# A change to a kernel

A Trainium2 kernel in raw Bass. Each change is traced through the code before it is run; then its result is given, and at the end why.

## The inputs

From the reference program:

~~~python
D_MODEL = 1024
BATCH = 1
SEQ = 256
DEPTH = 2
GRID_W = 64
CTX_LEN = 256
N_MOD = 9
NA_HEADS = 8
HEAD_DIM = 64
NA_WIDTH = NA_HEADS * HEAD_DIM
NA_KH = 8
NA_KW = 16
POOL_GROUPS = 4
POOL_CH = 128
POOL_WIDTH = POOL_GROUPS * POOL_CH
POOL_WINDOWS = (2, 4, 8, 16)
MIX_WIDTH = NA_WIDTH + POOL_WIDTH
IN_WIDTH = 3 * NA_WIDTH + POOL_WIDTH
D_FF = 2816
ROPE_THETA = 10000.0
ROPE_PAIRS = HEAD_DIM // 4
RMS_EPS = 1e-6
NEG_INF = -1e30
DEPTH_2 = 4
CHUNK = 64
N_MIXERS = 3
N_GLA = (DEPTH_2 + 2) // 3
N_MLA = (DEPTH_2 + 1) // 3
N_CONV = DEPTH_2 // 3
ALPHA = (2 * DEPTH_2) ** 0.25
BETA = (8 * DEPTH_2) ** -0.25
LN_EPS = 1e-5
PLE_DIM = 256
D_FF_2 = 4 * D_MODEL
MAX_OFFSET = 4096
GLA_HEADS = 4
GLA_DK = D_MODEL // 2 // GLA_HEADS
GLA_DV = D_MODEL // GLA_HEADS
GLA_GATE_RANK = 16
GLA_TAU = 16.0
GLA_HK = GLA_HEADS * GLA_DK
GLA_HV = GLA_HEADS * GLA_DV
GLA_SPLITS = [GLA_HK, 2 * GLA_HK, 2 * GLA_HK + GLA_HV, 2 * GLA_HK + GLA_HV + D_MODEL]
MLA_HEADS = 8
MLA_NOPE = 128
def setup_inputs(seed=0):
    out = dict(first_inputs(seed))
    for name, value in second_inputs(seed + 1).items():
        if name != "x":
            out[name + "_2"] = value
    return out
def setup_inputs(seed=0):
    import zlib
    import numpy as np
    out = dict(_drawn_inputs(seed))
    spreads = {}
    factors = {'b_mod': 3.867,
     'na_rpb': 8.0,
     'pool_scale': 3.437,
     'gla_b_gate_2': 7.887,
     'gla_norm_g_2': 8.0,
     'mla_q_norm_2': 8.0,
     'mla_kv_norm_2': 8.0}
    for name, (base, spread) in spreads.items():
        noise = np.random.default_rng([zlib.crc32(name.encode()), seed]).standard_normal(out[name].shape)
        drawn = base * np.exp(spread * noise) if base else spread * noise
        out[name] = __import__('jax').numpy.asarray(drawn.astype(out[name].dtype))
    for name, factor in factors.items():
        out[name] = (out[name] * factor).astype(out[name].dtype)
    return out
~~~

## The kernel

This version passes the check below. Parts that the changes do not touch are left out, as marked.

~~~python
from contextlib import ExitStack
import numpy as np
import concourse.bass as bass
from concourse import mybir
F32 = mybir.dt.float32
F32R = mybir.dt.float32r
I32 = mybir.dt.int32
ALU = mybir.AluOpType
ACT = mybir.ActivationFunctionType
AX = mybir.AxisListType
P = 128
D = 1024
DK = D // P
T = 256
TT = 2 * T
# ... lines 16 to 20 left out
GRID_W = 64
# ... lines 22 to 29 left out
GLA_HEADS, GLA_DK, GLA_DV, GLA_RANK, GLA_TAU = 4, 128, 256, 16, 16.0
# ... lines 31 to 34 left out
RAW, CUT = 4, 2
# ... lines 36 to 42 left out
        self.sem, self.n = sem, 0
# ... lines 44 to 51 left out
        self.rows = None
        self.lag = (0, 0)
        self.root = None
# ... lines 55 to 165 left out
def build(nc, A, out, upto=99):
    with ExitStack() as ctx:
        def sb(name, shape, dt=F32, scope=ctx):
            return scope.enter_context(nc.sbuf_tensor(name, shape, dt))
# ... lines 170 to 176 left out
        xt = sb("xt", [P, DK, TT])
# ... lines 178 to 192 left out
        picks = sb("picks", [P, 4, P])
        fac = sb("fac", [P, DK, 2])
# ... lines 195 to 197 left out
        banks = ctx.enter_context(nc.psum_tensor("bank", [P, 8, 512], F32))
        bank = [banks[:, i, :] for i in range(8)]
# ... lines 200 to 286 left out
        def walk(who, e):
# ... lines 288 to 318 left out
            def load(n, i, step, src, kt=DK, width=SC, view=None):
                if not sp:
                    return
                dst = w_raw[:, n % RAW, 0:kt, 0:width] if view is None else view(w_raw[:, n % RAW, :, :])
# ... lines 323 to 328 left out
                e.dma_start(dst, s).then_inc(landed[n % RAW], 16)
            def cut(m, i=None, step=0, halves=(0, 1)):
                if total and m >= total[0]:
                    return
                for half in halves:
# ... lines 334 to 341 left out
                    if dve:
                        e.wait_ge(S.hi_ready.sem, val(2 * m + half + 1, i, 2 * step))
                        e.tensor_tensor(lo, raw, hi.bitcast(F32), ALU.subtract).then_inc(S.lo_ready.sem, 1)
# ... lines 345 to 383 left out
            def mod_rows(i, j, per):
# ... lines 385 to 405 left out
                if dve:
# ... lines 407 to 409 left out
                    e.tensor_copy(at.rows[:, j % 2, :], b).then_inc(S.mod_rows.sem, 1)
# ... lines 411 to 504 left out
            def cut_hidden(i, p, per, n, base):
# ... lines 506 to 509 left out
                for m in range(2):
                    if dve:
                        e.wait_ge(S.hidden_hi.sem, val(base[1] + 2 * p + m + 1, i, 2 * per))
                        e.tensor_tensor(hidden_at(h_lo_f, p, m, i, per, n), tmp_y[:, m, 0:n],
                                        hidden_at(h_hi_f, p, m, i, per, n).bitcast(F32), ALU.subtract).then_inc(S.hidden_lo.sem, 1)
# ... lines 515 to 570 left out
            def to_z(n, add=False):
                def evict(i, p, per, used, b, ms):
                    for m in ms:
                        dst = part(z_f, (2 * p + m) * TT, i, 2 * per * TT, n)
                        if act and not add:
                            e.wait_ge(S.slot_used.sem, used(m))
                            e.activation(dst, b[m][:, 0:n], ACT.Copy).then_inc(S.act_evicted.sem, 1)
                        if dve and add:
                            e.wait_ge(S.slot_used.sem, used(m))
                            e.tensor_tensor(dst, dst, b[m][:, 0:n], ALU.add).then_inc(S.dve_evicted.sem, 1)
                return evict
            def copy_to(flat, width, n, scale=1.0, func=ACT.Copy):
                def evict(i, p, per, used, b, ms):
                    if act:
                        for m in ms:
                            e.wait_ge(S.slot_used.sem, used(m))
                            e.activation(part(flat, (2 * p + m) * width, i, 2 * per * width, n), b[m][:, 0:n],
                                         func, scale=scale).then_inc(S.act_evicted.sem, 1)
# ... lines 589 to 591 left out
            def token_major(w, first_col, slots, n, dst, between=None):
# ... lines 593 to 599 left out
                for s in range(slots):
# ... lines 601 to 620 left out
                    if dve:
                        e.wait_ge(S.slot_used.sem, 2 * nn + 2)
                        for t in range(tb):
                            e.tensor_copy(dst(t, s), bank[s % 2 * tb + t][:, 0:SC]).then_inc(S.dve_evicted.sem, 1)
# ... lines 625 to 628 left out
            def group_sums(dst, src, n, start, stop):
                w = n // 4
                for g in range(4):
                    mm = e.matmul(dst[32 * g:32 * g + 32, 0:w], ones[:, 0:32], src[:, g * w:g * w + w], start=start, stop=stop)
                mm.then_inc(S.pe.sem, 1)
# ... lines 634 to 640 stand in the diff
                    if act:
                        if k >= 2:
                            e.wait_ge(S.pe.sem, S.pe.n if after_pairs and k % 2 == 0 else S.pe.n - 1)
                        if ready:
                            e.wait_ge(ready[0].sem, ready[1])
# ... lines 646 to 654 left out
            def pair_sum(src, k, n, square, ready):
                pair = tmp_g[:, :, 0:n]
                if square:
                    if act:
# ... lines 659 to 661 left out
                        e.activation(pair, src(slice(k, k + 2)), ACT.Square).then_inc(S.act.sem, 1)
                    S.act.n += 1
                if dve:
# ... lines 665 to 670 left out
                    x, y = (pair[:, 0, :], pair[:, 1, :]) if square else (src(k), src(k + 1))
                    e.tensor_tensor(pair[:, 0, :], x, y, ALU.add).then_inc(S.dve.sem, 1)
                S.dve.n += 1
                if pe:
                    e.wait_ge(S.dve.sem, S.dve.n)
                    group_sums(bank[6], pair[:, 0, :], n, k == 0, False)
# ... lines 677 to 680 left out
            def z_sums(n, by, square):
                base = by.n
                def sums(p):
                    if 2 * p + 2 < DK:
                        pair_sum(lambda k: z[:, k, 0:n], 2 * p, n, square, (by, base + 2 * p + 2))
                        return
                    for m in range(2):
                        column_sum(lambda k: z[:, k, 0:n], 2 * p + m, DK, n, square, (by, base + 2 * p + m + 1), True)
                return sums
            def inverse_root(n, scale, eps, to=7):
                small = r_tmp[:, 0:n // 4]
                if act:
                    e.wait_ge(S.pe.sem, S.pe.n)
                    e.activation(small, bank[6][:, 0:n // 4], ACT.Sqrt, bias=stat[:, eps:eps + 1], scale=scale).then_inc(S.act.sem, 1)
                S.act.n += 1
                if dve:
                    e.wait_ge(S.act.sem, S.act.n)
                    e.reciprocal(small, small).then_inc(S.dve.sem, 1)
                S.dve.n += 1
                if pe:
                    e.wait_ge(S.dve.sem, S.dve.n)
                    spread(bank[to], small, n)
                S.pe.n += 1
                if dve:
                    e.wait_ge(S.pe.sem, S.pe.n)
                at.root = bank[to]
            def vec(name, row, n=1):
                return cols[:, COL[name] + row:COL[name] + row + n]
            def streams(n):
                return [(s, slice(s * T, s * T + T)) for s in range(n // T)]
            def fetch_table(func):
                if act:
                    e.activation(stat[:, 2:3], stat[:, 8:9], func)
            def factor(layer, g_row, chunk, add, times):
                if dve:
                    g = vec("norm_g", (layer * 6 + g_row) * DK, DK).unsqueeze(2).to_broadcast([P, DK, 2])
                    e.scalar_tensor_tensor(out=fac[:, :, :], in0=mod_vec(layer, chunk), scalar=add if add else times,
                                           in1=g, op0=ALU.add if add else ALU.mult, op1=ALU.mult).then_inc(S.dve.sem, 1)
                S.dve.n += 1
            def pre_sums(n, to=7):
                if at.x_ready:
                    for k in range(DK):
                        column_sum(lambda k: xt[:, k, 0:n], k, DK, n, True, (S.dve, at.x_ready[k]))
                else:
                    border()
                    column_sums(lambda k: xt[:, k, 0:n], DK, n, True)
                at.x_ready = None
                inverse_root(n, 1.0, 0, to)
            def pre_norm(layer, g_row, chunk, n, summed=False):
                if not summed:
                    pre_sums(n)
                elif act or dve:
                    e.wait_ge(S.mod_done.sem, S.mod_done.n)
                factor(layer, g_row, chunk + 1, 1.0, None)
                if dve:
                    e.wait_ge(S.dve.sem, S.dve.n)
                shift = mod_vec(layer, chunk)
                tiles = [(k, s, c) for k in range(DK) for s, c in streams(n)]
                lag = len(tiles) // DK + 1
                scaled, done = {}, {}
                for j in range(len(tiles) + lag):
                    if j < len(tiles):
                        k, s, c = tiles[j]
                        if dve:
                            e.scalar_tensor_tensor(out=z[:, k, c], in0=xt[:, k, c], scalar=fac[:, k, s:s + 1],
                                                   in1=at.root[:, c], op0=ALU.mult, op1=ALU.mult).then_inc(S.dve.sem, 1)
                        S.dve.n += 1
                        if act:
                            e.wait_ge(S.dve.sem, S.dve.n)
                            e.activation(a_hi[:, k, c], z[:, k, c], ACT.Identity, bias=shift[:, k, s:s + 1]).then_inc(S.act.sem, 1)
                        S.act.n += 1
                        scaled[j] = S.act.n
                    if j >= lag:
                        k, s, c = tiles[j - lag]
                        if dve:
                            e.wait_ge(S.act.sem, scaled[j - lag])
                            e.scalar_tensor_tensor(out=a_lo[:, k, c], in0=z[:, k, c], scalar=shift[:, k, s:s + 1],
                                                   in1=a_hi[:, k, c].bitcast(F32), op0=ALU.add,
                                                   op1=ALU.subtract).then_inc(S.dve.sem, 1)
# ... lines 760 to 762 left out
            def post_norm(layer, g_row, chunk, n, times):
                border()
                inverse_root(n, 1.0, 0)
                factor(layer, g_row, chunk, None, times)
                if dve:
                    e.wait_ge(S.dve.sem, S.dve.n)
                tiles = [(k, s, c) for k in range(DK) for s, c in streams(n)]
                base = S.dve.n
                for j in range(len(tiles) + 1):
                    if dve and j < len(tiles):
                        k, s, c = tiles[j]
                        e.scalar_tensor_tensor(out=z[:, k, c], in0=z[:, k, c], scalar=fac[:, k, s:s + 1],
                                               in1=at.root[:, c], op0=ALU.mult, op1=ALU.mult).then_inc(S.dve.sem, 1)
                    if dve and j:
                        k, s, c = tiles[j - 1]
                        e.wait_ge(S.dve.sem, base + max(2 * j - 2, 1))
                        e.tensor_tensor(xt[:, k, c], xt[:, k, c], z[:, k, c], ALU.add).then_inc(S.dve.sem, 1)
                S.dve.n += 2 * len(tiles)
                each = n // T
                at.x_ready = [min(base + 2 * ((k + 1) * each - 1) + 3, S.dve.n) for k in range(DK)]
            def hidden_ready(tiles):
# ... lines 784 to 787 left out
            def ffn(layer, f, n, mod_a, mod_down, mod_b, mod_down_b=0):
                pre_norm(layer, 4 * f, 6 * f, n, layer == 0 and f == 0)
                parts = [(0, 16), (16, FT - 16)] if n == TT else [(0, FT)]
# ... lines 791 to 806 left out
            def attention(pairs, keys, biased, bias, scores, values, p_buf, pt_buf, out_at, finish):
# ... lines 808 to 814 left out
                def score(u):
                    return banks[:, 2 * (u % 2):2 * (u % 2) + 2, 0:span(u)]
                def turned_bank(u):
                    return banks[:, 4:6, 0:span(u)]
# ... lines 819 to 828 left out
                for t in range(U + 3):
                    if pe:
# ... lines 831 to 841 left out
                        if 0 <= t - 2 < U:
                            u = t - 2
                            pair, q = u // 2, u % 2
                            e.wait_ge(S.turned.sem, b_turn + u + 1)
                            if q == 0 and pair >= 2:
                                e.wait_ge(S.o_lo_done.sem, b_lo + pair - 1)
                            blocks = span(u) // P
                            order = [(kb, m) for kb in range(blocks) for m in range(2)] if side_by_side else [(kb, m) for m in range(2) for kb in range(blocks)]
                            for kb, m in order:
                                rows, col = out_at(q, m)
                                mm = e.matmul(bank[6 + pair % 2][rows, col:col + P], values(pair, m, kb), pt_buf[:, u % 2, m, kb * P:kb * P + P],
                                              start=kb == 0, stop=kb == blocks - 1)
                            mm.then_inc(S.mixed.sem, 1)
                    if dve:
# ... lines 856 to 873 left out
                        if t >= 3 and (t - 3) % 2:
                            pair = (t - 3) // 2
                            e.wait_ge(S.o_hi_done.sem, b_hi + pair + 1)
                            e.tensor_tensor(finish(pair, a_lo), o_view(pair, side_by_side), finish(pair, a_hi).bitcast(F32),
                                            ALU.subtract).then_inc(S.o_lo_done.sem, 1)
                    if act:
# ... lines 880 to 889 left out
                        if t >= 3 and (t - 3) % 2:
                            pair = (t - 3) // 2
                            e.wait_ge(S.mixed.sem, b_mix + t - 2)
                            e.activation(finish(pair, a_hi), o_view(pair, side_by_side), ACT.Copy).then_inc(S.o_hi_done.sem, 1)
# ... lines 894 to 905 left out
            def o_view(pair, side_by_side):
                if side_by_side:
                    return bank[6 + pair % 2][:, 0:T]
                return bank[6 + pair % 2].rearrange("p (m t) -> p m t", t=T)
            def side_load(dst, src):
                if pool:
                    e.dma_start(dst, src).then_inc(side_sem, 16)
# ... lines 913 to 915 left out
            def begin():
                if pool:
                    e.memset(ones[:, :], 1.0 / D).then_inc(S.pool.sem, 1)
                    e.memset(picks[:, :, :], 0.0).then_inc(S.pool.sem, 1)
                    e.wait_ge(S.pool.sem, 2)
                    for g in range(4):
                        e.memset(picks[32 * g:32 * g + 1, g, :], 1.0).then_inc(S.pool.sem, 1)
# ... lines 923 to 929 left out
                def table_load(dst, src):
                    if act:
                        e.dma_start(dst, src).then_inc(table_sem, 16)
# ... lines 933 to 963 left out
                if act:
                    e.wait_ge(S.dve.sem, S.dve.n)
                    e.wait_ge(S.pool.sem, S.pool.n)
                    e.activation(c_pad[:, :, 0], vec("c", 0, DK), ACT.Silu).then_inc(S.act.sem, 1)
                    e.activation(c_pad[:, :, 1], vec("c_ctx", 0, DK), ACT.Silu).then_inc(S.act.sem, 1)
# ... lines 969 to 971 left out
            def turn_x():
                if pe:
                    side_wait()
                for j, (k, s) in enumerate((k, s) for k in range(DK) for s in range(2)):
# ... lines 976 to 983 left out
                    if dve and s == 0:
                        e.wait_ge(S.pe.sem, S.pe.n)
                        e.tensor_copy(xt[:, k, 0:T], bank[j % 4][:, 0:T]).then_inc(by.sem, 1)
                    if act and s == 1:
                        e.wait_ge(S.pe.sem, S.pe.n)
                        e.activation(xt[:, k, T:TT], bank[j % 4][:, 0:T], ACT.Copy).then_inc(by.sem, 1)
# ... lines 990 to 1028 left out
            def mask_bias():
                if dve:
                    side_wait()
                    for q in range(2):
                        rows = bias[:, q, :, :].rearrange("p h (r c) -> p (h r) c", c=GRID_W)
                        e.tensor_tensor(rows, rows, Z["na_mask"][:, :].unsqueeze(1).to_broadcast([P, NA_HEADS * ROWS, GRID_W]),
# ... lines 1035 to 1037 left out
            def pool_windows(n):
# ... lines 1039 to 1046 left out
                views = [(lambda t: t[:, 0:320].rearrange("p (r c) -> p r c", r=ROWS), GRID_W, Z["pool_row"], slice(0, T), ROWS)]
                if n == TT:
                    views.append((lambda t: t[:, 320:592].rearrange("p (r c) -> p r c", r=1), T, Z["pool_ctx"], slice(T, TT), 1))
                for g, w in enumerate(POOL_WINDOWS):
                    for of, length, inv, tok, rows in views:
                        a, b = of(Z["pool_a"]), of(Z["pool_b"])
                        u = ut[:, g, tok].rearrange("p (r c) -> p r c", r=rows)
# ... lines 1054 to 1061 left out
                        step(lambda: e.tensor_tensor(b[:, :, 0:length], a[:, :, o:o + length],
                                                     inv[:, g, :].unsqueeze(1).to_broadcast([P, rows, length]), ALU.mult))
                        step(lambda: e.tensor_tensor(u, b[:, :, 0:length], u, ALU.subtract))
            def pool_products(layer, n):
                base_p, base_a, base_d = S.pe.n, S.act.n, S.dve.n
                for g in range(4):
                    b = bank[6 + g % 2][:, 0:n]
                    scale = vec("pool_scale", layer * 4 + g)
# ... lines 1070 to 1076 left out
                    if act:
                        e.wait_ge(S.pe.sem, base_p + g + 1)
                        e.activation(a_hi[:, 4 + g, 0:n], b, ACT.Copy, scale=scale).then_inc(S.act.sem, 1)
                    if dve:
                        e.wait_ge(S.act.sem, base_a + g + 1)
                        e.scalar_tensor_tensor(out=a_lo[:, 4 + g, 0:n], in0=b, scalar=scale, in1=a_hi[:, 4 + g, 0:n].bitcast(F32),
                                               op0=ALU.mult, op1=ALU.subtract).then_inc(S.dve.sem, 1)
# ... lines 1084 to 1086 left out
            def mix(layer, last):
                n = T if last else TT
                pre_norm(layer, 2, 3, TT)
# ... lines 1090 to 1105 left out
                gemm(w, [(0, DK)], 2, 2, a_op(n), copy_to(qk_f, TT, n, HEAD_DIM ** -0.5), S.act_evicted)
                gemm(w, [(0, DK)], 2, 2, a_op(TT), copy_to(qk_f[:, 4 * TT:], TT, TT), S.act_evicted, first_col=NA_WIDTH)
                qk_done = S.act_evicted.n
                gemm(w, [(0, DK)], 2, 2, a_op(n), copy_to(ut[:].rearrange("p a t -> p (a t)"), TT, n), S.act_evicted,
# ... lines 1110 to 1113 left out
                token_major(w, 2 * NA_WIDTH, 2, TT, lambda t, s: v_na[:, t, s * SC:(s + 1) * SC], mask_bias())
# ... lines 1115 to 1118 left out
                def head_rows(m):
                    return slice(m * HEAD_DIM, (m + 1) * HEAD_DIM)
                def na_out(q, m):
                    return head_rows(m), q * P
                def na_values(first):
                    return lambda pair, m, kb: v_na[:, first + kb, (2 * pair + m) * HEAD_DIM:(2 * pair + m + 1) * HEAD_DIM]
                attention(NA_HEADS // 2, (TT, TT), (T, T), lambda pair, q: bias[:, q, 2 * pair:2 * pair + 2, :],
                          lambda pair, m, q: [(qk[head_rows(m), pair, q * P:q * P + P], qk[head_rows(m), 4 + pair, :])],
                          na_values(0), prob, probT, na_out, lambda pair, buf: buf[:, pair, 0:T])
                if not last:
                    if not pool:
                        border(but=S.pool)
                    attention(NA_HEADS // 2, (T, T), None, None,
                              lambda pair, m, q: [(qk[head_rows(m), pair, T + q * P:T + q * P + P], qk[head_rows(m), 4 + pair, T:TT])],
                              na_values(2), prob, probT, na_out, lambda pair, buf: buf[:, pair, T:TT])
# ... lines 1134 to 1148 left out
            def cut_x():
                done = {}
                for k in range(DK):
                    if act:
# ... lines 1153 to 1155 left out
                        e.activation(a_hi[:, k, 0:T], xt[:, k, 0:T], ACT.Copy).then_inc(S.act.sem, 1)
                    S.act.n += 1
                    if dve:
                        e.wait_ge(S.act.sem, S.act.n)
                        e.tensor_tensor(a_lo[:, k, 0:T], xt[:, k, 0:T], a_hi[:, k, 0:T].bitcast(F32), ALU.subtract).then_inc(S.dve.sem, 1)
# ... lines 1161 to 1163 left out
            def product_norm(w, kgs, rhs, row):
# ... lines 1165 to 1170 left out
                    e.wait_ge(S.dve_evicted.sem, last[1] - lag[1])
                wm = matrix(w) if sp else None
                tile = lambda t: z[:, t, 0:T]
                pair_sum = lambda p: tmp_y[:, p % 2, 0:T]
                pair_squares = lambda p: tmp_g[:, p % 2, :].rearrange("p (m t) -> p m t", t=T)
                squares_sum = lambda p: r_tmp[:, T:TT] if p == 1 else tmp_g[:, 0, 0:T]
                centre, centre_sum, mean, power = tmp_y[:, 0, T:TT], bank[5][:, 0:T], bank[6], bank[7]
                far, root, quarter = bank[5][:, 0:T], bank[4][:, 0:T], T // 4
                mean_s, mean_2, small = (tmp_y[:, 1, T:T + quarter], tmp_y[:, 1, T + quarter:T + 2 * quarter], r_tmp[:, 0:quarter])
                summed, shifted, squared, powered = {}, {}, {}, {}
                said = Counts(a=0, d=0)
                def evict(t, b, used):
                    if dve:
                        e.wait_ge(S.slot_used.sem, used)
                        if t < 6:
                            e.scalar_tensor_tensor(out=tile(t), in0=xt[:, t, 0:T], scalar=ALPHA, in1=b[:, 0:T], op0=ALU.mult,
# ... lines 1187 to 1201 left out
                def shift_pair(p):
                    if dve:
# ... lines 1204 to 1206 left out
                        for t in (2 * p, 2 * p + 1):
                            if p < 3:
                                e.tensor_tensor(tile(t), tile(t), centre, ALU.subtract).then_inc(S.dve.sem, 1)
                            else:
                                e.scalar_tensor_tensor(out=tile(t), in0=xt[:, t, 0:T], scalar=ALPHA, in1=centre, op0=ALU.mult,
                                                       op1=ALU.subtract).then_inc(S.dve.sem, 1)
# ... lines 1213 to 1236 left out
                def total_of(dst, src, by, count, start=False, stop=False):
                    if pe:
                        e.wait_ge(by.sem, count)
                        if dst is centre_sum:
                            e.matmul(dst, ones[:, :], src, start=start, stop=stop).then_inc(S.pe.sem, 1)
                        else:
                            group_sums(dst, src, T, start, stop)
# ... lines 1244 to 1279 left out
                for p in range(4):
                    b = bank[2 * (p % 2):2 * (p % 2) + 2]
                    for g, (k0, kt) in enumerate(kgs):
# ... lines 1283 to 1301 left out
                        if p == 1 and g == 0:
                            if act:
                                e.wait_ge(S.pe.sem, S.pe.n)
                                e.activation(centre, centre_sum, ACT.Copy, scale=4.0).then_inc(S.act.sem, 1)
# ... lines 1306 to 1336 left out
                total_of(power, tmp_g[:, 1, T:TT], S.act, squared[4], stop=True)
                if act:
                    e.wait_ge(S.pe.sem, of_mean)
                    e.activation(mean_s, mean[:, 0:quarter], ACT.Copy).then_inc(S.act.sem, 1)
                S.act.n += 1
                if pe:
                    e.wait_ge(S.act.sem, S.act.n)
                    e.wait_ge(S.dve.sem, shifted[3])
                    spread(far, mean_s, T)
                S.pe.n += 1
                far_done = S.pe.n
                def centre_tile(k):
                    if dve:
                        e.tensor_tensor(tile(k), tile(k), far, ALU.subtract).then_inc(S.dve.sem, 1)
                    S.dve.n += 1
                    centred[k] = S.dve.n
                if dve:
                    e.wait_ge(S.act.sem, S.act.n)
                    e.tensor_tensor(mean_2, mean_s, mean_s, ALU.mult).then_inc(S.dve.sem, 1)
                    e.wait_ge(S.pe.sem, far_done - 1)
                    e.wait_ge(S.dve.sem, S.dve.n + 1)
                    e.tensor_tensor(small, power[:, 0:quarter], mean_2, ALU.subtract).then_inc(S.dve.sem, 1)
                S.dve.n += 2
                if act:
                    e.wait_ge(S.dve.sem, S.dve.n)
                    e.activation(small, small, ACT.Sqrt, bias=stat[:, 1:2]).then_inc(S.act.sem, 1)
                S.act.n += 1
                if dve:
                    e.wait_ge(S.act.sem, S.act.n)
                    e.reciprocal(small, small).then_inc(S.dve.sem, 1)
                S.dve.n += 1
                if pe:
                    e.wait_ge(S.dve.sem, S.dve.n)
                    spread(root, small, T)
                S.pe.n += 1
                rooted = S.pe.n
                centred, scaled, done = {}, {}, {}
                if dve:
                    e.wait_ge(S.pe.sem, far_done)
                    e.wait_ge(S.dve_evicted.sem, base + 8)
                centre_tile(0)
                centre_tile(1)
                if dve:
                    e.wait_ge(S.pe.sem, rooted)
                for k in range(DK + 1):
                    if k < DK:
                        if dve:
                            e.wait_ge(S.dve.sem, centred[k])
                            e.scalar_tensor_tensor(out=tile(k), in0=tile(k), scalar=vec("ln_g_2", row + k), in1=root,
                                                   op0=ALU.mult, op1=ALU.mult).then_inc(S.dve.sem, 1)
                        S.dve.n += 1
                        if act:
                            e.wait_ge(S.dve.sem, S.dve.n)
                            e.activation(a_hi[:, k, 0:T], tile(k), ACT.Identity, bias=vec("ln_b_2", row + k)).then_inc(S.act.sem, 1)
                            e.activation(xt[:, k, 0:T], tile(k), ACT.Identity, bias=vec("ln_b_2", row + k)).then_inc(S.act.sem, 1)
                        S.act.n += 2
                        scaled[k] = S.act.n - 1
                    if k:
                        m = k - 1
                        if dve:
                            e.wait_ge(S.act.sem, scaled[m])
                            e.scalar_tensor_tensor(out=a_lo[:, m, 0:T], in0=tile(m), scalar=vec("ln_b_2", row + m),
                                                   in1=a_hi[:, m, 0:T].bitcast(F32), op0=ALU.add, op1=ALU.subtract).then_inc(S.dve.sem, 1)
# ... lines 1400 to 1430 left out
            def wide_slot(src, kt, width, tiles, go_on=True, later=None):
# ... lines 1432 to 1434 left out
                if pe:
                    e.wait_ge(S.lo_ready.sem, 2 * n + 2)
                    hi, lo = view(cut_slot(w_hi, n)), view(cut_slot(w_lo, n))
                    for j, (dst, ops) in enumerate(tiles):
                        if later and j == later[0]:
                            later[1]()
                        for k in range(kt):
                            mm = three(dst, *ops(hi, lo, k), k == 0, k == kt - 1)
# ... lines 1443 to 1448 left out
            p_in, p_hi, p_lo, pj = xt[:, 0:2, T:TT], a_hi[:, 0:2, T:TT], a_lo[:, 0:2, T:TT], xt[:, :, T:TT]
# ... lines 1450 to 1454 left out
            def ple_turn():
                base_p = S.pe.n
                for k in range(2):
# ... lines 1458 to 1470 left out
                    if dve:
                        e.wait_ge(S.act.sem, S.act.n)
                        e.tensor_tensor(p_lo[:, k, :], b, p_hi[:, k, :].bitcast(F32), ALU.subtract).then_inc(S.dve.sem, 1)
# ... lines 1474 to 1493 left out
            def ple(i):
# ... lines 1495 to 1497 left out
                def gated(i, p, per, used, b, ms):
                    for m in ms:
# ... lines 1500 to 1503 left out
                        if dve:
# ... lines 1505 to 1508 left out
                            e.tensor_tensor(xt[:, t, 0:T], xt[:, t, 0:T], tmp_y[:, m, 0:T], ALU.add).then_inc(S.dve.sem, 1)
# ... lines 1510 to 1517 left out
            def a_from(src, made, used):
                base_a, base_d = S.act.n, S.dve.n
                for k in range(DK):
# ... lines 1521 to 1525 left out
                    if dve:
                        e.wait_ge(S.act.sem, base_a + k + 1)
                        e.tensor_tensor(a_lo[:, k, 0:T], src(k), a_hi[:, k, 0:T].bitcast(F32), ALU.subtract).then_inc(S.dve.sem, 1)
# ... lines 1529 to 1538 left out
            def gla(j, i):
# ... lines 1540 to 1550 left out
                def decays():
# ... lines 1552 to 1571 left out
                    if act:
                        e.wait_ge(S.pe.sem, S.pe.n)
                        for h in range(GLA_HEADS):
                            e.activation(e_l[:, h, :], bank[4 + h % 2][:, (h // 2) * T:(h // 2) * T + T], ACT.Identity,
                                         bias=vec("gla_b_gate_2", j * GLA_HEADS + h)).then_inc(S.act.sem, 1)
# ... lines 1577 to 1719 left out
                quarter = T // 4
# ... lines 1721 to 1741 left out
                small = r_tmp[:, 0:GLA_HEADS * quarter]
                if act:
                    e.wait_ge(S.pe.sem, S.pe.n)
                    e.activation(small, bank[6][:, 0:GLA_HEADS * quarter], ACT.Sqrt, bias=stat[:, 0:1], scale=D / GLA_DV).then_inc(S.act.sem, 1)
                S.act.n += 1
                if dve:
                    e.wait_ge(S.act.sem, S.act.n)
                    e.reciprocal(small, small).then_inc(S.dve.sem, 1)
# ... lines 1750 to 1762 left out
                for t in range(DK + 2):
# ... lines 1764 to 1774 left out
                    if t >= 2:
                        m = t - 2
                        if dve:
                            e.wait_ge(S.act.sem, scaled[m])
                            e.tensor_tensor(a_lo[:, m, 0:T], qg_kg(m), a_hi[:, m, 0:T].bitcast(F32), ALU.subtract).then_inc(S.dve.sem, 1)
# ... lines 1780 to 1808 left out
            def mla(j, i):
# ... lines 1810 to 1818 left out
                c_out, quarter = S.act_evicted.n, T // 4
                small = [r_tmp[:, c * quarter:(c + 1) * quarter] for c in range(2)]
                root = [bank[7][:, 0:T], bank[5][:, 0:T]]
# ... lines 1822 to 1840 left out
                def invert(c):
                    if act:
                        e.wait_ge(S.pe.sem, summed[c])
                        e.activation(small[c], bank[6][:, 0:quarter], ACT.Sqrt, bias=stat[:, 0:1], scale=D / 256).then_inc(S.act.sem, 1)
                    S.act.n += 1
                    if dve:
                        e.wait_ge(S.act.sem, S.act.n)
                        e.reciprocal(small[c], small[c]).then_inc(S.dve.sem, 1)
# ... lines 1849 to 1856 left out
                def scale(c, name):
                    made = []
                    for t in range(3):
# ... lines 1860 to 1871 left out
                        if t:
                            k = 2 * c + t - 1
                            if dve:
                                e.wait_ge(S.act.sem, made[t - 1])
                                e.tensor_tensor(a_lo[:, k, 0:T], c_in[:, k, :], a_hi[:, k, 0:T].bitcast(F32), ALU.subtract).then_inc(S.dve.sem, 1)
# ... lines 1877 to 1905 left out
                scale(1, "mla_kv_norm_2")
# ... lines 1907 to 1918 left out
                low = slice(64, 128)
                bc = lambda t: t[low, :].unsqueeze(1).to_broadcast([64, 4, T])
                def turned(dst, src, other, cos, sin):
                    for out_, x, y, op in ((dst, src, cos, ALU.mult), (other, other, sin, ALU.mult), (dst, dst, other, ALU.add)):
                        step(lambda: e.tensor_tensor(out_, x, y, op))
                read = []
                for half in range(2):
# ... lines 1926 to 1935 left out
                    for x in range(2):
                        hs, b = slice(4 * half + 2 * x, 4 * half + 2 * x + 2), slice(b0 + 2 * x, b0 + 2 * x + 2)
                        if act:
                            e.wait_ge(S.slot_used.sem, 2 * at.slot)
                            e.activation(qn[:, hs, :], banks[:, b, 0:T], ACT.Copy, scale=MLA_SCALE).then_inc(S.act.sem, 1)
                            e.activation(qr[64:128, hs, :], banks[64:128, b, T:TT], ACT.Copy, scale=MLA_SCALE).then_inc(S.act.sem, 1)
                            e.activation(qs[64:96, hs, :], banks[96:128, b, T:TT], ACT.Copy, scale=MLA_SCALE).then_inc(S.act.sem, 1)
                        S.act.n += 3
                        if dve:
                            e.wait_ge(S.act.sem, S.act.n)
                            e.tensor_scalar(qs[96:128, hs, :], banks[64:96, b, T:TT], MLA_SCALE, None, ALU.mult).then_inc(S.dve.sem, 1)
# ... lines 1947 to 1957 left out
                for half in range(2):
# ... lines 1959 to 1970 left out
                    hs = slice(4 * half, 4 * half + 4)
# ... lines 1972 to 1987 left out
                attention(MLA_HEADS // 2, keys, keys, lambda pair, q: mask_m[:, q, 0:keys[q]].unsqueeze(1).to_broadcast([P, 2, keys[q]]),
                          lambda pair, m, q: [(qn[:, 2 * pair + m, q * P:q * P + P], kn[:, 2 * pair + m, 0:keys[q]]),
                                              (qr[low, 2 * pair + m, q * P:q * P + P], kr[low, 0, 0:keys[q]])],
                          lambda pair, m, kb: v_m[:, kb, (2 * pair + m) * MLA_V:(2 * pair + m + 1) * MLA_V],
                          prob_m, probT_m, lambda q, m: (slice(0, P), m * T + q * P), lambda pair, buf: buf[:, 2 * pair:2 * pair + 2, 0:T])
# ... lines 1993 to 1997 left out
            def conv(j, i):
# ... lines 1999 to 2016 left out
                def taps():
                    for k in range(DK):
                        for tap in range(3):
                            x, f = cu[:, k, tap:tap + T], vec("conv_w_2", tap * DK + k)
# ... lines 2021 to 2038 left out
            def finish():
                border()
                base_p, base_d = S.pe.n, S.dve.n
                for j, (b, k4) in enumerate((b, k4) for b in range(2) for k4 in range(2)):
                    if pe:
                        for k in range(4):
                            mm = e.transpose(bank[j][:, k * P:k * P + P], xt[:, k4 * 4 + k, b * P:b * P + P], eye[:, :])
# ... lines 2046 to 2055 left out
                    e.wait_ge(S.stored.sem, 32)
            def shift_by(columns):
                if not total:
                    shift_from.append((at.slot, columns))
            def network():
                yield begin()
                turn_x()
                pad_bias()
                pre_sums(TT, 6)
                mods(1, 4)
                mods(1, 4)
                at.rows = rows_mod
                if pool or act or dve:
                    side_wait()
                cut(0)
                cut(1)
                yield
                for layer in range(DEPTH):
                    last = layer == DEPTH - 1
                    yield ffn(layer, 0, TT, 2 * (not last), 2 * (not last), 2 * last, 1 * (not last))
                    yield mix(layer, last)
                    if not last:
                        yield ffn(layer, 1, TT, 2, 2, 2)
# ... lines 2079 to 2110 left out
INPUTS = (
# ... lines 2112 to 2114 left out
    "conv_w_in_2", "conv_w_2", "conv_w_out_2", "ln_g_2", "ln_b_2", "mlp_w1_2", "mlp_w2_2", "ple_w_gate_2", "ple_w_proj_2",
# ... lines 2116 to 2129 left out
~~~

## The check

Each version is built for the chip and then run in the instruction-level simulator with its race detector on. The run must end, and the outputs must be finite and agree with the reference within bounds. A version can fail by a data race, a semaphore race, a deadlock, NaN or inf, wrong values, a read of memory that it has not written, or a refusal by the build. The simulator fills memory that was never written with NaN and refuses most reads of bytes that still belong to an earlier tile.

## Change 1, to the kernel above

~~~diff
--- before.py
+++ after.py
@@ -634,7 +634,8 @@
             def spread(dst, small, n):
                 w = n // 4
                 for g in range(4):
-                    mm = e.matmul(dst[:, g * w:g * w + w], picks[:, g, :], small[:, 0:w], start=True, stop=True)
+                    rows = slice(32 * g, 32 * g + 32)
+                    mm = e.matmul(dst[:, g * w:g * w + w], picks[rows, g, :], small[rows, 0:w], start=True, stop=True)
                 mm.then_inc(S.pe.sem, 1)
             def column_sum(src, k, tiles, n, square, ready=None, after_pairs=False):
                 if square:
~~~

### Trace

1. The diff has one hunk, in `spread`. Both operands of the four matmuls are cut from 128 partitions to `rows = slice(32 * g, 32 * g + 32)`. The destination `dst[:, g * w:g * w + w]`, the flags `start=True, stop=True` and the single increment `mm.then_inc(S.pe.sem, 1)` after the loop stay. Buffers touched: `picks`, `small` (in `r_tmp` or `mean_s`), and the PSUM bank given as `dst`.

2. Is the product the same? `begin` clears all of `picks`, waits `e.wait_ge(S.pool.sem, 2)`, then runs `e.memset(picks[32 * g:32 * g + 1, g, :], 1.0)`. In column block g the only non-zero row is 32g.
 - g=0: rows 0..31 hold the one at row 0.
 - g=1: rows 32..63 hold it at row 32.
 - g=3: rows 96..127 hold it at row 96.

 Each cut keeps its one and drops only zeros. So `dst[p, g*w + c] = small[32g, c]`, as before.

3. Are the rows of `small` written? `group_sums` writes `dst[32 * g:32 * g + 32, 0:w]` for four g, so all 128 partitions of `bank[6]` are filled. `inverse_root` takes the root over all partitions and inverts it with `e.reciprocal(small, small)`. `mean_s` is copied from `mean[:, 0:quarter]`, also all partitions. No unwritten byte is read.

4. Are the shapes legal? Stationary is [32, 128], moving is [32, w], output is [128, w]. With n=512, w=128; with n=256, w=64. Both operands start at the same partition, one of 0, 32, 64 and 96, which the Trainium skill's TensorE page lists as row positions. The output starts at partition 0, so the column tile is 0 and all four quadrants are written. The four column blocks end at 512 or at 256, inside one 2 KiB bank.

5. Do the repeated `start=True` matmuls destroy one another? Each clears bits of the bank, not data, and each block is one overwriting matmul with no later accumulation. Blocks 0..2 keep their values after block 3 starts.

6. Does the semaphore count move? There are still four matmuls and one increment on the last. `inverse_root` advances `S.pe.n` by 1 and DVE waits on that count. The TensorE page states that matmuls complete in program order even across row tiles, so an increment on g=3 covers g=0..2. No wait is lost.

7. What does the row cut change on the array? Before, every matmul used all four row groups, so consecutive ones shared the whole array. Now g=0 uses row group 0, g=1 row group 32, g=2 row group 64, g=3 row group 96. These are four distinct row tiles with nothing between them: the loop body holds only `e.matmul`, with no wait and no semaphore inside. The TensorE page says matmuls at `32i:32i+32` run concurrently, starting about 4 ns apart.

8. Where do these concurrent writes land? For `spread(bank[to], small, n)` with `to=7`, g=0 writes `bank[7][:, 0:128]` and g=1 writes `bank[7][:, 128:256]` when n is 512. The columns are disjoint, but the bank is the same and so are all four quadrants. The Trainium skill's PSUM page says different row tiles may not access one bank at the same time, that software must order them, and that two such writes of one tiling mode into one bank × quadrant raise a collision. FIFO start and completion order does not separate overlapping streams of 128 columns that start a few nanoseconds apart.

9. Does another line keep them apart? The wait in `inverse_root`, `e.wait_ge(S.dve.sem, S.dve.n)`, stands before g=0 only; `S.pe` is raised only after g=3. By contrast `group_sums` moves the output partition: column tiles in separate quadrants of one bank, which the same page allows. In `attention`, `score(u)` spans two banks for its two heads; the issue lines there are left out. Nothing in `spread` gives each row tile its own bank.

10. How often is it met? The first call is in `pre_sums(TT, 6)`, through `inverse_root` into `bank[6]`, the bank the sums came from. Its reads are over by then: ACT read it before DVE's reciprocal, which PE awaited. So the four-way overlap among the matmuls themselves is the fault, and it returns at every norm.

11. Weighing: values, initialised bytes, shapes and counts all hold. The fault is four unordered row-tile writes into one PSUM bank, met at the first norm. The remaining doubt is whether the detector models concurrency between two TensorE row tiles; if it does not, the numbers come out right. The forecast is a PSUM bank conflict reported as a data race.

Verdict before the run: it fails with a data race (chance of passing: 37 in 100).

### Result

The version failed with a data race.

~~~text
PsumBankConflict: PSUM bank conflict (core 0): PE WRITE(bank) and the earlier PE WRITE(bank) both use PSUM bank 6, partitions 0-31, and nothing orders them: the earlier instruction is PE instruction #69 and engine PE is only synchronized with PE instructions through #68. PSUM collision: two Tensor Engine matmuls from different row tiles (stationary operands at SBUF partitions 0 and 32, tiling mode 32x128) write the same PSUM bank quadrant (partitions 0-127 and 0-127) without ordering. The PE array runs different row tiles of one tiling mode concurrently; on trn2 this is NRT error 1004 (PSUM_COLLISION) at 4 or more fp32 columns per matmul and silently wrong sums at 1-2 columns.
Prior Instruction I-1046 :  PE Matmult wait:S[dve]>=5 out=[dt.float32@bank_set+3072:[[4096, 128], [1, 128]]] in=[dt.float32@r_tmp_set:[[512, 32], [1, 128]], dt.float32@picks_set:[[512, 32], [1, 128]]] start_tensor_calc=True stop_tensor_calc=True tile_size=(32, 128) tile_position=(0, 0) 
Current Instruction I-1047 :  PE Matmult out=[dt.float32@bank_set+3200:[[4096, 128], [1, 128]]] in=[dt.float32@r_tmp_set+16384:[[512, 32], [1, 128]], dt.float32@picks_set+16512:[[512, 32], [1, 128]]] start_tensor_calc=True stop_tensor_calc=True tile_size=(32, 128) tile_position=(32, 0) 
~~~

## Trying a fix

Step 8 found this fault and step 9 the missing order. PE #69 and I-1047 are g=0 and g=1 of the first `spread`: row tiles 0 and 32, columns 0..127 and 128..255 of bank 6 (offsets +3072, +3200). A repair must wait for completion between row tiles.

~~~diff
--- before.py
+++ after.py
@@ -197,4 +197,5 @@
         stat = sb("stat", [P, 24])
         banks = ctx.enter_context(nc.psum_tensor("bank", [P, 8, 512], F32))
+        spread_sem = ctx.enter_context(nc.semaphore())
         bank = [banks[:, i, :] for i in range(8)]
         Z = {}
@@ -632,10 +633,17 @@
                     mm = e.matmul(dst[32 * g:32 * g + 32, 0:w], ones[:, 0:32], src[:, g * w:g * w + w], start=start, stop=stop)
                 mm.then_inc(S.pe.sem, 1)
+            spreads = [0]
             def spread(dst, small, n):
                 w = n // 4
-                for g in range(4):
+                for j in range(4):
+                    g = 3 - j if spreads[0] % 2 else j
                     rows = slice(32 * g, 32 * g + 32)
+                    if j:
+                        e.wait_ge(spread_sem, 3 * spreads[0] + j)
                     mm = e.matmul(dst[:, g * w:g * w + w], picks[rows, g, :], small[rows, 0:w], start=True, stop=True)
+                    if j < 3:
+                        mm.then_inc(spread_sem, 1)
                 mm.then_inc(S.pe.sem, 1)
+                spreads[0] += 1
             def column_sum(src, k, tiles, n, square, ready=None, after_pairs=False):
                 if square:
~~~

Three completion waits separate the four row tiles. Alternate calls run g backwards, so one call ends and the next begins on the same row tile, even if both share a bank. `S.pe` still rises once per call, and the private count rises by 3, each increment following the previous wait. The risks are the unnamed semaphore's allocation and a conflict with a 32-row matmul in left-out lines, such as the rank-16 gate product. Both look smaller than the benefit. Chance of passing: 84 in 100.

The patched version passed the check.

The pass confirms that completion waits between the row tiles cure the fault, and that the unnamed semaphore is accepted; the patched version was not run on a chip. The 32-row operands stay, but the overlap of the four matmuls is given up. The try's sentence that a repair must wait for completion is too strong: a PSUM bank for each row tile would also keep them apart. The reversed order on alternate calls was not tested alone, so its need is unproven. That calls may share a bank back to back, and that the gate product might conflict, were guesses at left-out lines.

## Why change 1 failed

The deciding rule is in the message and on the Trainium skill's PSUM page: different row tiles may not access one bank at the same time, and software must order them. Before the change `spread` contracted over all 128 partitions, so its matmuls had only one row tile and queue order was enough.

A chip would be harmed: the PSUM page measures error 1004 on trn2 at 4 or more fp32 columns, and these matmuls write 128 or 64. This kernel on a chip: not run.

The trace in hindsight. The forecast of the trace was right. Step 8 decided it, step 7 supplied the four row positions, and step 10 named the first call and its bank. Step 10's "it returns at every norm" goes beyond the print: the calls in `inverse_root` and `product_norm` are visible, but the corresponding lines of `gla` and `mla` are left out, so that part is a guess. The doubt in step 11, whether the detector models two row tiles of TensorE, is settled by the message. The patched version passed, so the check found no second fault behind this one.

To carry over. When a matmul's contraction is cut to a 32- or 64-partition slice that varies between neighbouring matmuls of one tiling mode, check that the different row tiles write different PSUM banks or quadrants, or are ordered by a wait for the earlier matmul's completion or an explicit drain; disjoint columns of one bank × quadrant do not separate them.
